# A change to a kernel

A Trainium2 kernel in Tile. Each change is traced through the code before it is run; then its result is given, and at the end why.

## The inputs

From the reference program:

~~~python
D_MODEL = 1024
BATCH = 1
SEQ = 1024
DEPTH = 1
GRID_W = 64
CTX_LEN = 256
N_Q_HEADS = 8
N_KV_HEADS = 2
HEAD_DIM = 64
GROUP = N_Q_HEADS // N_KV_HEADS
ATTN_DIM = N_Q_HEADS * HEAD_DIM
KV_DIM = N_KV_HEADS * HEAD_DIM
CONV_DIM = D_MODEL - ATTN_DIM
MIX_DIM = ATTN_DIM + CONV_DIM
CONV_K = 3
OFF_K = ATTN_DIM
OFF_V = OFF_K + KV_DIM
OFF_B = OFF_V + KV_DIM
OFF_C = OFF_B + CONV_DIM
OFF_U = OFF_C + CONV_DIM
MIX_IN_DIM = OFF_U + CONV_DIM
D_FF = 2816
N_MOD = 9
ROPE_THETA = 10000.0
Q_BLOCK = 128
ATTN_SCALE = HEAD_DIM ** -0.5
EPS = 1e-6
kernel_name = "hybrid_dit_attn_shortconv_macaron"
_drawn_inputs = setup_inputs
def setup_inputs(seed: int = 0) -> dict:
    key = jax.random.key(seed)
    ks = jax.random.split(key, 24)
    f32 = jnp.float32
    nrm = lambda k, shape, s: jax.random.normal(k, shape, f32) * s
    gain = lambda k, shape: 1.0 + 0.05 * jax.random.normal(k, shape, f32)
    return {
        "x": nrm(ks[0], (BATCH, SEQ, D_MODEL), 1.0),
        "c": nrm(ks[1], (BATCH, D_MODEL), 1.0),
        "ctx": nrm(ks[2], (BATCH, CTX_LEN, D_MODEL), 1.0),
        "c_ctx": nrm(ks[3], (D_MODEL,), 1.0),
        "w_ada": nrm(ks[4], (DEPTH, D_MODEL, N_MOD * D_MODEL), 0.5 * D_MODEL ** -0.5),
        "b_ada": nrm(ks[5], (DEPTH, N_MOD * D_MODEL), 0.02),
        "norm_ffn1": gain(ks[6], (DEPTH, D_MODEL)),
        "w_ffn1_in": nrm(ks[7], (DEPTH, D_MODEL, 2 * D_FF), D_MODEL ** -0.5),
        "w_ffn1_out": nrm(ks[8], (DEPTH, D_FF, D_MODEL), D_FF ** -0.5),
        "norm_mix": gain(ks[9], (DEPTH, D_MODEL)),
        "w_mix_in": nrm(ks[10], (DEPTH, D_MODEL, MIX_IN_DIM), D_MODEL ** -0.5),
        "q_norm": gain(ks[11], (DEPTH, HEAD_DIM)),
        "k_norm": gain(ks[12], (DEPTH, HEAD_DIM)),
        "conv_w": nrm(ks[13], (DEPTH, CONV_K, CONV_DIM), CONV_K ** -0.5),
        "attn_out_norm": gain(ks[14], (DEPTH, ATTN_DIM)),
        "conv_out_norm": gain(ks[15], (DEPTH, CONV_DIM)),
        "w_mix_out": nrm(ks[16], (DEPTH, MIX_DIM, D_MODEL), MIX_DIM ** -0.5),
        "norm_ffn2": gain(ks[17], (DEPTH, D_MODEL)),
        "w_ffn2_in": nrm(ks[18], (DEPTH, D_MODEL, 2 * D_FF), D_MODEL ** -0.5),
        "w_ffn2_out": nrm(ks[19], (DEPTH, D_FF, D_MODEL), D_FF ** -0.5),
        "final_norm": gain(ks[20], (D_MODEL,)),
    }
def setup_inputs(seed=0):
    import zlib
    import numpy as np
    out = dict(_drawn_inputs(seed))
    spreads = {}
    factors = {'ctx': 3.343,
     'norm_ffn1': 7.09,
     'norm_mix': 3.115,
     'q_norm': 8.0,
     'k_norm': 8.0,
     'attn_out_norm': 26.546,
     'conv_out_norm': 24.854,
     'norm_ffn2': 7.902}
    for name, (base, spread) in spreads.items():
        noise = np.random.default_rng([zlib.crc32(name.encode()), seed]).standard_normal(out[name].shape)
        drawn = base * np.exp(spread * noise) if base else spread * noise
        out[name] = __import__('jax').numpy.asarray(drawn.astype(out[name].dtype))
    for name, factor in factors.items():
        out[name] = (out[name] * factor).astype(out[name].dtype)
    return out
~~~

## The kernel

This version passes the check below.

~~~python
from contextlib import ExitStack
import concourse.bass as bass
from concourse import mybir
from concourse._compat import with_exitstack
F32 = mybir.dt.float32
F32R = mybir.dt.float32r
AF = mybir.ActivationFunctionType
ALU = mybir.AluOpType
AX = mybir.AxisListType
P = 128
D = 1024
KD = D // P
SEQ = 1024
CTX = 256
DFF = 2816
NF = DFF // P
HD = 64
EPS = 1e-6
SCALE = HD ** -0.5
NKEY = SEQ + CTX
NKT = NKEY // P
@with_exitstack
def layer_kernel(
    ctx: ExitStack,
    tc,
    x_d,
    c_d,
    ctx_d,
    cctx_d,
    wada_d,
    bada_d,
    nf1_d,
    wi1_d,
    wo1_d,
    nmix_d,
    wmi_d,
    qn_d,
    kn_d,
    conv_d,
    an_d,
    cn_d,
    wmo_d,
    nf2_d,
    wi2_d,
    wo2_d,
    fin_d,
    const_d,
    rope_d,
    out_d,
):
    nc = tc.nc
    pe, act, dve, sp = nc.tensor, nc.scalar, nc.vector, nc.sync
    base = ctx.enter_context(tc.tile_pool(name="base", bufs=1))
    wp = ctx.enter_context(tc.tile_pool(name="wp", bufs=1))
    tp = ctx.enter_context(tc.tile_pool(name="tp", bufs=1))
    def slot(tag, shape, dt, name):
        return base.tile(shape, dt, tag=tag, name=name)
    def t2(name, shape=None, dt=F32):
        return tp.tile(shape or [P, 512], dt, tag="t2", name=name, bufs=6)
    cst = base.tile([P, 148], F32, name="cst")
    sp.dma_start(cst, const_d)
    ident = cst[:, 0:128]
    ones1 = cst[:, 128:129]
    blk2 = cst[:, 130:132]
    epst = base.tile([P, 1], F32, name="epst")
    dve.memset(epst, EPS)
    oh = base.tile([P, 4, 4], F32R, name="oh")
    ohf = cst[:, 132:148].rearrange("p (a b) -> p a b", a=4)
    act.copy(oh, ohf)
    rows = tp.tile([P, P], F32, tag="t2", name="rows", bufs=6)
    crow = tp.tile([16, P], F32, tag="t2", name="crow", bufs=6)
    sp.dma_start(crow[0:8, :], c_d.rearrange("o (a b) -> (o a) b", b=P))
    sp.dma_start(crow[8:16, :], cctx_d.rearrange("(a b) -> a b", b=P))
    dve.memset(rows, 0.0)
    r0 = 0
    off = {}
    for nm, ap, n in (
        ("b", bada_d, 72), ("nf1", nf1_d, 8), ("nmix", nmix_d, 8), ("nf2", nf2_d, 8),
        ("fin", fin_d, 8), ("an", an_d, 4), ("cn", cn_d, 4),
    ):
        src = ap.rearrange("o (a b) -> (o a) b", b=P) if nm != "fin" else ap.rearrange("(a b) -> a b", b=P)
        sp.dma_start(rows[r0:r0 + n, :], src)
        off[nm] = r0
        r0 += n
    sp.dma_start(rows[r0:r0 + 12, :], conv_d.rearrange("t (a b) -> (t a) b", b=P))
    off["cw"] = r0
    r0 += 12
    for nm, ap in (("qn", qn_d), ("kn", kn_d)):
        sp.dma_start(rows[r0:r0 + 1, 0:64], ap)
        sp.dma_start(rows[r0:r0 + 1, 64:128], ap)
        off[nm] = r0
        r0 += 1
    cols = base.tile([P, P], F32, name="cols")
    cs = base.tile([P, 2, 8], F32, name="cs")
    mod = base.tile([P, 2, 9, 8], F32, name="mod")
    amod = base.tile([P, 2, 3, 8], F32, name="amod")
    qgain = base.tile([P, 1], F32, name="qgain")
    def col(nm, i=0, n=1):
        return cols[:, off[nm] + i:off[nm] + i + n]
    xs_d = [tc.dram_tile([P, KD, 512], F32, name=f"xs{b}") for b in range(2)]
    psum = ctx.enter_context(tc.tile_pool(name="ps", bufs=1, space=bass.MemoryType.PSUM))
    psbufs = {"in": 4, "o": 3, "m": 1}
    def ps(tag, shape, name):
        return psum.tile(shape, F32, tag=tag, name=name, bufs=psbufs[tag])
    pt0 = ps("m", [P, 16], "pt0")
    pe.transpose(pt0, crow[0:16, :], ident[0:16, 0:16])
    act.activation(cs.rearrange("p a b -> p (a b)"), pt0, AF.Silu)
    pt1 = ps("m", [P, P], "pt1")
    pe.transpose(pt1, rows, ident)
    dve.tensor_copy(cols, pt1)
    dve.tensor_scalar(qgain, col("qn"), SCALE, None, op0=ALU.mult)
    def raw(name):
        return wp.tile([P, 1024], F32, tag="raw", name=name, bufs=3)
    def finish_mod(j, ms):
        for m in ms:
            if m in (1, 4, 7):
                i = (1, 4, 7).index(m)
                nm = ("nf1", "nmix", "nf2")[i]
                dve.scalar_tensor_tensor(amod[:, j, i, :], mod[:, j, m, :], 1.0, col(nm, 0, 8),
                                         op0=ALU.add, op1=ALU.mult)
            if m in (2, 8):
                dve.tensor_scalar(mod[:, j, m, :], mod[:, j, m, :], 0.5, None, op0=ALU.mult)
    def ada_head_steps():
        pm = [ps("in", [2, 512], f"pm{i}") for i in range(4)]
        for k in range(KD):
            for m in range(2):
                w = raw("wa")
                sp.dma_start(w, wada_d[k * P:(k + 1) * P, m * D:(m + 1) * D])
                for hh in range(2):
                    pe.matmul(pm[2 * m + hh], cs[:, :, k], w[:, hh * 512:(hh + 1) * 512],
                              start=(k == 0), stop=(k == KD - 1))
            yield
        mrow = slot("A3", [2, 4, 512], F32, "mrow")
        for i in range(4):
            act.copy(mrow[:, i, :], pm[i])
        pc = ps("m", [P, 2, 8, 2], "pc")
        for m in range(2):
            for d in range(8):
                pe.transpose(pc[:, m, d, :], mrow[:, 2 * m + d // 4, (d % 4) * P:(d % 4 + 1) * P],
                             ident[0:2, 0:2])
        for j in range(2):
            dve.tensor_tensor(mod[:, j, 0:2, :], pc[:, :, :, j],
                              col("b", 0, 16).rearrange("p (m d) -> p m d", m=2), op=ALU.add)
            finish_mod(j, (0, 1))
        yield
    def ada_steps(pairs):
        n = len(pairs)
        acc = slot("A2", [P, n, 1024], F32, "acc")
        for m in sorted(set(m for _, m in pairs)):
            idx = [i for i, (_, mm) in enumerate(pairs) if mm == m]
            for k in range(KD):
                w = raw("wa")
                sp.dma_start(w, wada_d[k * P:(k + 1) * P, m * D:(m + 1) * D])
                for i in idx:
                    j = pairs[i][0]
                    if k == 0:
                        dve.tensor_scalar(acc[:, i, :], w, cs[:, j, k:k + 1], None, op0=ALU.mult)
                    else:
                        dve.scalar_tensor_tensor(acc[:, i, :], w, cs[:, j, k:k + 1], acc[:, i, :],
                                                 op0=ALU.mult, op1=ALU.add)
                yield
        rowt = slot("A3", [n, 2, 512], F32, "rowt")
        for hh in range(2):
            pr = ps("m", [n, 512], "pr")
            for i in range(n):
                hi = t2("ahi", dt=F32R)
                lo = t2("alo", dt=F32R)
                a = acc[:, i, hh * 512:(hh + 1) * 512]
                act.copy(hi, a)
                dve.tensor_tensor(lo, a, hi.bitcast(F32), op=ALU.subtract)
                pe.matmul(pr, oh[:, i, 0:n], hi, start=(i == 0), stop=False)
                pe.matmul(pr, oh[:, i, 0:n], lo, start=False, stop=(i == n - 1))
            act.copy(rowt[:, hh, :], pr)
            yield
        pc = ps("m", [P, 8, n], "pc2")
        for d in range(8):
            pe.transpose(pc[:, d, :], rowt[:, d // 4, (d % 4) * P:(d % 4 + 1) * P], ident[0:n, 0:n])
        for i, (j, m) in enumerate(pairs):
            dve.tensor_tensor(mod[:, j, m, :], pc[:, :, i], col("b", 8 * m, 8), op=ALU.add)
        for i, (j, m) in enumerate(pairs):
            finish_mod(j, (m,))
        yield
    class Blk:
        pass
    def mkblk(name, N, j, t0, xtags, htags):
        b = Blk()
        b.name, b.N, b.j, b.t0, b.htags = name, N, j, t0, htags
        if len(xtags) == 2:
            b.x = [slot(t, [P, 4, N], F32, f"x_{name}") for t in xtags]
        else:
            t = slot(xtags[0], [P, 8, N], F32, f"x_{name}")
            b.x = [t[:, 0:4, :], t[:, 4:8, :]]
        return b
    def xd(b, d):
        return b.x[d // 4][:, d % 4, :]
    def load_x(b, src):
        for t in range(b.N // P):
            xt = tp.tile([P, 1024], F32, tag="hh", name="xtok", bufs=2)
            sp.dma_start(xt, src[t * P:(t + 1) * P, :])
            for half in range(2):
                pt = ps("o", [P, 4, P], "ptx")
                for d in range(4):
                    pe.transpose(pt[:, d, :], xt[:, (half * 4 + d) * P:(half * 4 + d + 1) * P], ident)
                act.copy(b.x[half][:, :, t * P:(t + 1) * P], pt)
            yield
    def rstd_bcast(s, N, nfeat, name):
        nt = N // P
        ss = ps("m", [P, nt], "ss")
        for t in range(nt):
            pe.matmul(ss[:, t:t + 1], s[:, t * P:(t + 1) * P], ones1, start=True, stop=True)
        sd = tp.tile([P, nt], F32, tag="sd", name="sd", bufs=2)
        act.activation(sd, ss, AF.Sqrt, scale=1.0 / nfeat, bias=epst)
        rs = tp.tile([P, nt], F32, tag="rs", name="rs", bufs=2)
        dve.reciprocal(rs, sd)
        rb = ps("m", [P, N], "rb")
        for t in range(nt):
            pe.matmul(rb[:, t * P:(t + 1) * P], rs[:, t:t + 1].to_broadcast([P, P]), ident,
                      start=True, stop=True)
        r = tp.tile([P, N], F32, tag="rbs", name="rbs", bufs=1)
        act.copy(r, rb)
        return r
    def sumsq(chunks, N):
        s = t2("ssum", [P, N])
        act.activation(s, chunks[0], AF.Square)
        for ch in chunks[1:]:
            q = t2("sq", [P, N])
            act.activation(q, ch, AF.Square)
            dve.tensor_tensor(s, s, q, op=ALU.add)
        return s
    def split_h(b, dt_name):
        hi = slot(b.htags[0], [P, KD, b.N], F32R, f"h{b.name}h")
        lo = slot(b.htags[1], [P, KD, b.N], F32R, f"h{b.name}l")
        return hi, lo
    def norm_mod_steps(b, which):
        N = b.N
        s = t2("ssum", [P, N])
        act.activation(s, xd(b, 0), AF.Square)
        for d in range(1, KD):
            q = t2("sq", [P, N])
            act.activation(q, xd(b, d), AF.Square)
            dve.tensor_tensor(s, s, q, op=ALU.add)
            if d % 2 == 1:
                yield
        r = rstd_bcast(s, N, D, b.name)
        yield
        hi, lo = split_h(b, "h")
        sh = (0, 3, 6)[which]
        for d in range(KD):
            t = t2("nt", [P, N])
            dve.scalar_tensor_tensor(t, xd(b, d), amod[:, b.j, which, d:d + 1], r,
                                     op0=ALU.mult, op1=ALU.mult)
            bias = mod[:, b.j, sh, d:d + 1]
            act.activation(hi[:, d, :], t, AF.Identity, bias=bias)
            dve.scalar_tensor_tensor(lo[:, d, :], t, bias, hi[:, d, :].bitcast(F32),
                                     op0=ALU.add, op1=ALU.subtract)
            if d % 2 == 1:
                yield
        b.h = (hi, lo)
        yield
    def norm_mod(b, which):
        for _ in norm_mod_steps(b, which):
            pass
    def wunit(src, shape3, name):
        r = raw("wr")
        rv = r.rearrange("p (a b) -> p a b", a=shape3) if shape3 else r
        sp.dma_start(rv, src)
        w = wp.tile([P, 2, 1024], F32R, tag="wu", name=name, bufs=5)
        act.copy(w[:, 0, :], r)
        dve.tensor_tensor(w[:, 1, :], r, w[:, 0, :].bitcast(F32), op=ALU.subtract)
        return w
    def wcols(w_d, c0, name):
        return wunit(w_d[:, c0:c0 + P].rearrange("(k p) c -> p k c", p=P), KD, name)
    def wrows(w_d, r0, name):
        return wunit(w_d[r0:r0 + P, :], None, name)
    def proj(pt, w, b):
        hi, lo = b.h
        for k in range(KD):
            wh = w[:, 0, k * P:(k + 1) * P]
            wl = w[:, 1, k * P:(k + 1) * P]
            pe.matmul(pt, wh, hi[:, k, :], start=(k == 0), stop=False)
            pe.matmul(pt, wh, lo[:, k, :], start=False, stop=False)
            pe.matmul(pt, wl, hi[:, k, :], start=False, stop=(k == KD - 1))
    class FFN:
        def __init__(self, blocks, wi, wo, gm):
            self.blocks, self.wi, self.wo, self.gm = blocks, wi, wo, gm
            self.T = sum(b.N for b in blocks)
            self.offs = {}
            o = 0
            for b in blocks:
                self.offs[b.name] = o
                o += b.N
            self.st = [dict() for _ in range(NF)]
        def load(self, f):
            st = self.st[f]
            if "g" not in st:
                st["g"] = wcols(self.wi, f * P, "wg")
                st["u"] = wcols(self.wi, DFF + f * P, "wu_")
        def load_o(self, f):
            self.st[f]["o"] = wrows(self.wo, f * P, "wo")
        def gate(self, f, b):
            st = self.st[f]
            if "hh" not in st:
                st["hh"] = tp.tile([P, 2, self.T], F32R, tag="hh", name="hh", bufs=2)
            st["pg" + b.name] = ps("in", [P, b.N], "pg")
            proj(st["pg" + b.name], st["g"], b)
        def up(self, f, b):
            st = self.st[f]
            pu = ps("in", [P, b.N], "pu")
            proj(pu, st["u"], b)
            hh, o = st["hh"], self.offs[b.name]
            sg = t2("sg", [P, b.N])
            act.activation(sg, st["pg" + b.name], AF.Silu)
            dve.tensor_tensor(sg, sg, pu, op=ALU.mult)
            act.copy(hh[:, 0, o:o + b.N], sg)
            dve.tensor_tensor(hh[:, 1, o:o + b.N], sg, hh[:, 0, o:o + b.N].bitcast(F32), op=ALU.subtract)
        def out(self, f, b, d, c0=0, n=None):
            st = self.st[f]
            n = n or b.N
            w, hh, o = st["o"], st["hh"], self.offs[b.name] + c0
            po = ps("o", [P, n], "po")
            wh = w[:, 0, d * P:(d + 1) * P]
            wl = w[:, 1, d * P:(d + 1) * P]
            pe.matmul(po, wh, hh[:, 0, o:o + n], start=True, stop=False)
            pe.matmul(po, wh, hh[:, 1, o:o + n], start=False, stop=False)
            pe.matmul(po, wl, hh[:, 0, o:o + n], start=False, stop=True)
            xv = xd(b, d)[:, c0:c0 + n]
            dve.scalar_tensor_tensor(xv, po, mod[:, b.j, self.gm, d:d + 1], xv, op0=ALU.mult, op1=ALU.add)
        def run(self, side=None, first_split=False, tail=None):
            blocks = self.blocks
            for f in range(NF):
                self.load(f)
                if f == 0 and first_split:
                    self.load(1)
                    for b in blocks:
                        for ff in range(2):
                            self.gate(ff, b)
                            self.up(ff, b)
                    groups = []
                elif f == 1 and first_split:
                    groups = []
                elif f == NF - 1 and tail is not None:
                    tail(f)
                    return
                else:
                    groups = [(k, b) for b in blocks for k in (self.gate, self.up)]
                chunks = [(b, d) for b in blocks for d in range(KD)] if f > 0 else []
                ng = max(len(groups), 1)
                per = -(-len(chunks) // ng)
                for i in range(ng):
                    if groups:
                        groups[i][0](f, groups[i][1])
                    for b, d in chunks[i * per:(i + 1) * per]:
                        self.out(f - 1, b, d)
                self.load_o(f)
                if side is not None:
                    side(f)
            for b in blocks:
                for d in range(KD):
                    self.out(NF - 1, b, d)
    def adv(gen, n=1):
        for _ in range(n):
            if next(gen, "end") == "end":
                return False
        return True
    L0 = mkblk("0", 512, 0, 0, ("X0a", "X0b"), ("A0", "A1"))
    L1 = mkblk("1", 512, 0, 512, ("X1a", "X1b"), ("A2", "A3"))
    CX = mkblk("c", 256, 1, 1024, ("XCa", "XCb"), ("HC0", "HC1"))
    gx0 = load_x(L0, x_d[0:512])
    gxc = load_x(CX, ctx_d)
    ga = ada_head_steps()
    for k in range(KD):
        adv(ga)
        if k < 4:
            adv(gx0)
    adv(gx0, 9)
    adv(ga, 9)
    norm_mod(L0, 0)
    adv(gxc, 9)
    norm_mod(CX, 0)
    gens = [
        ada_steps([(0, 2), (1, 2)]),
        load_x(L1, x_d[512:1024]),
        ada_steps([(0, 3), (0, 4), (1, 3), (1, 4)]),
        ada_steps([(0, 5), (0, 6), (0, 7), (0, 8)]),
    ]
    def side_a(f):
        n = 11 if f == 0 else 3
        for _ in range(n):
            while gens and not adv(gens[0]):
                gens.pop(0)
        if f == NF - 1:
            while gens:
                if not adv(gens[0]):
                    gens.pop(0)
            norm_mod(L1, 0)
    FFN([L0, CX], wi1_d, wo1_d, 2).run(side_a, first_split=True)
    kst_cc = []
    v_c = base.tile([P, 2, 2, P], F32R, name="v_c")
    def qk_raw(pt, N, gain, dst, ss):
        act.activation(dst, pt, AF.Identity, scale=gain)
        sq = t2("qsq", [P, N])
        act.activation(sq, pt, AF.Square)
        for t in range(N // P):
            pe.matmul(ss[:, t, :], sq[:, t * P:(t + 1) * P], blk2, start=True, stop=True)
    def qk_rs(ss, nt, name):
        n = nt * 2
        sd = tp.tile([P, 32], F32, tag="sd", name=name + "sd", bufs=2)
        act.activation(sd[:, 0:n], ss.rearrange("p a b -> p (a b)"), AF.Sqrt, scale=1.0 / HD, bias=epst)
        rs = tp.tile([P, 32], F32, tag="rs", name=name + "rs", bufs=2)
        dve.reciprocal(rs[:, 0:n], sd[:, 0:n])
        return rs[:, 0:n].rearrange("p (a b) -> p a b", b=2)
    def qk_scale(g, N, rs, tabs, dst):
        nt = N // P
        rx = t2("rx", [P, nt, 2, HD])
        dve.tensor_copy(rx, rs.unsqueeze(3).to_broadcast([P, nt, 2, HD]))
        rb = ps("o", [P, N], "qrb")
        for t in range(nt):
            pe.matmul(rb[:, t * P:(t + 1) * P], rx[:, t].rearrange("p a b -> p (a b)"), ident,
                      start=True, stop=True)
        if tabs is not None:
            ct, st = tabs
            sw = t2("qsw", [P, N])
            gp = g.rearrange("(a b) n -> a b n", b=2)
            wp_ = sw.rearrange("(a b) n -> a b n", b=2)
            sp.dma_start(wp_[:, 0, :], gp[:, 1, :])
            sp.dma_start(wp_[:, 1, :], gp[:, 0, :])
            dve.tensor_tensor(g, g, ct, op=ALU.mult)
            dve.tensor_tensor(sw, sw, st, op=ALU.mult)
            dve.tensor_tensor(g, g, sw, op=ALU.add)
        dve.tensor_tensor(dst, g, rb, op=ALU.mult)
    def expand_k(kf, kst, c0, N):
        for g in range(2):
            src = kf[g * HD:(g + 1) * HD, :]
            hi0 = kst[g][g * HD:(g + 1) * HD, 0, c0:c0 + N]
            for r in range(2):
                act.copy(kst[g][r * HD:(r + 1) * HD, 0, c0:c0 + N], src)
            for r in range(2):
                dve.tensor_tensor(kst[g][r * HD:(r + 1) * HD, 1, c0:c0 + N], src, hi0.bitcast(F32),
                                  op=ALU.subtract)
    def make_v(pt, N, vt, t0):
        vf = t2("vf", [P, N])
        act.copy(vf, pt)
        nt = N // P
        pv = ps("o", [P, nt, P], "pvt")
        for t in range(nt):
            pe.transpose(pv[:, t, :], vf[:, t * P:(t + 1) * P], ident)
        for g in range(2):
            src = pv[:, :, g * HD:(g + 1) * HD]
            hi = vt[:, t0:t0 + nt, g, 0:HD]
            act.copy(hi, src)
            dve.tensor_tensor(vt[:, t0:t0 + nt, g, HD:P], src, hi.bitcast(F32), op=ALU.subtract)
    def ctx_kv():
        kt_ = slot("XCb", [P, 2, 2, CTX], F32R, "kstc")
        kst_cc.extend([kt_[:, 0], kt_[:, 1]])
        kst_c = kst_cc
        w = wcols(wmi_d, 512, "wk")
        pt = ps("in", [P, CTX], "pk")
        proj(pt, w, CX)
        kf = t2("kfc", [P, CTX])
        ss = ps("m", [P, 2, 2], "kss")
        qk_raw(pt, CTX, col("kn"), kf, ss)
        qk_scale(kf, CTX, qk_rs(ss, 2, "kc"), None, kf)
        expand_k(kf, kst_c, 0, CTX)
        w = wcols(wmi_d, 640, "wv")
        pt = ps("in", [P, CTX], "pv")
        proj(pt, w, CX)
        make_v(pt, CTX, v_c, 0)
    def spill(b, i):
        for h in range(2):
            sp.dma_start(xs_d[i][:, 4 * h:4 * h + 4, :], b.x[h])
    gens_b = [norm_mod_steps(CX, 1), norm_mod_steps(L0, 1)]
    kv_done = []
    def side_b(f):
        if f >= 1:
            for _ in range(2):
                if gens_b and not adv(gens_b[0]):
                    gens_b.pop(0)
                    if len(gens_b) == 1:
                        ctx_kv()
                    else:
                        spill(L0, 0)
    FFN([L1], wi1_d, wo1_d, 2).run(side_b)
    assert not gens_b
    norm_mod(L1, 1)
    spill(L1, 1)
    cu = [slot(f"HC{i}", [P, 2, SEQ + 2], F32, f"cu{i}") for i in range(2)]
    for i in range(2):
        dve.memset(cu[i][:, :, 0:1], 0.0)
        dve.memset(cu[i][:, :, SEQ + 1:SEQ + 2], 0.0)
    sT = [None, None]
    def cu_proj(b, j):
        w = wcols(wmi_d, 1280 + j * P, "wc")
        pc = ps("in", [P, 512], "pcc")
        proj(pc, w, b)
        ct = t2("cgate")
        act.copy(ct, pc)
        w = wcols(wmi_d, 1792 + j * P, "wuu")
        pu = ps("in", [P, 512], "puu")
        proj(pu, w, b)
        dve.tensor_tensor(cu[j // 2][:, j % 2, 1 + b.t0:1 + b.t0 + 512], ct, pu, op=ALU.mult)
    def b_proj(b, j):
        w = wcols(wmi_d, 768 + j * P, "wb")
        pb = ps("in", [P, 512], "pbb")
        proj(pb, w, b)
        return pb
    def conv_do(i, j, dst):
        t0 = 512 * i
        z = cu[j // 2][:, j % 2, :]
        dve.tensor_scalar(dst, z[:, t0:t0 + 512], col("cw", j), None, op0=ALU.mult)
        dve.scalar_tensor_tensor(dst, z[:, t0 + 1:t0 + 513], col("cw", 4 + j), dst,
                                 op0=ALU.mult, op1=ALU.add)
        dve.scalar_tensor_tensor(dst, z[:, t0 + 2:t0 + 514], col("cw", 8 + j), dst,
                                 op0=ALU.mult, op1=ALU.add)
    tabs = {}
    def btabs(i):
        if i not in tabs:
            tabs[i] = slot("XCa", [P, 2, 512], F32, "tabs")
            sp.dma_start(tabs[i], rope_d[:, :, 512 * i:512 * i + 512])
        return tabs[i][:, 0, :], tabs[i][:, 1, :]
    def k_proj(b, i, dst):
        w = wcols(wmi_d, 512, "wk")
        pt = ps("in", [P, 512], "pk")
        proj(pt, w, b)
        ss = ps("m", [P, 4, 2], "kss")
        qk_raw(pt, 512, col("kn"), dst, ss)
        qk_scale(dst, 512, qk_rs(ss, 4, "k"), btabs(i), dst)
    def v_proj(b, i, vt):
        w = wcols(wmi_d, 640, "wv")
        pt = ps("in", [P, 512], "pv")
        proj(pt, w, b)
        make_v(pt, 512, vt, 4 * i)
    def q_proj(b, i, qf):
        ss = ps("m", [P, 16, 2], "qss")
        for t in range(4):
            w = wcols(wmi_d, t * P, "wq")
            pt = ps("in", [P, 512], "pq")
            proj(pt, w, b)
            qk_raw(pt, 512, qgain, qf[:, t, :], ss[:, 4 * t:4 * t + 4, :])
        return qk_rs(ss, 16, "q")
    def q_rope(i, qf, rs, t):
        qk_scale(qf[:, t, :], 512, rs[:, 4 * t:4 * t + 4, :], btabs(i), qf[:, t, :])
    def expand_q(qf, qst, t):
        e, o = qst[:, 2 * t, :], qst[:, 2 * t + 1, :]
        act.copy(e[0:64, :], qf[0:64, :])
        act.copy(o[64:128, :], qf[64:128, :])
        dve.tensor_tensor(e[64:128, :], qf[0:64, :], e[0:64, :].bitcast(F32), op=ALU.subtract)
        dve.tensor_tensor(o[0:64, :], qf[64:128, :], o[64:128, :].bitcast(F32), op=ALU.subtract)
    sT[0] = tp.tile([P, 4, 512], F32, tag="hh", name="sT0", bufs=2)
    for j in range(4):
        cu_proj(L0, j)
        act.copy(sT[0][:, j, :], b_proj(L0, j))
    q0 = slot("X0a", [P, 4, 512], F32, "q0")
    rs0 = q_proj(L0, 0, q0)
    k0 = slot("X1b", [P, 512], F32, "k0")
    v_l = slot("X1a", [P, 8, 2, P], F32R, "v_l")
    k_proj(L0, 0, k0)
    v_proj(L0, 0, v_l)
    qst = [slot(f"A{i}", [P, 8, 512], F32R, f"qst{i}") for i in range(2)]
    sT[1] = tp.tile([P, 4, 512], F32, tag="hh", name="sT1", bufs=2)
    for j in range(4):
        q_rope(0, q0, rs0, j)
        cu_proj(L1, j)
        expand_q(q0[:, j, :], qst[0], j)
        t = t2("cv")
        conv_do(0, j, t)
        dve.tensor_tensor(sT[0][:, j, :], sT[0][:, j, :], t, op=ALU.mult)
        conv_do(1, j, sT[1][:, j, :])
    q1 = slot("X0b", [P, 4, 512], F32, "q1")
    rs1 = q_proj(L1, 1, q1)
    k1 = t2("k1")
    k_proj(L1, 1, k1)
    kst = [slot(f"HC{g}", [P, 2, SEQ], F32R, f"kst{g}") for g in range(2)]
    expand_k(k0, kst, 0, 512)
    expand_k(k1, kst, 512, 512)
    v_proj(L1, 1, v_l)
    for j in range(4):
        pb = b_proj(L1, j)
        dve.tensor_tensor(sT[1][:, j, :], sT[1][:, j, :], pb, op=ALU.mult)
        if j < 3:
            q_rope(1, q1, rs1, j)
            expand_q(q1[:, j, :], qst[1], j)
    aT = [slot(f"X0{'ab'[i]}", [P, 4, 512], F32, f"aT{i}") for i in range(2)]
    KTS = ((0, 1, 2), (3, 4), (5, 6, 7), (8, 9))
    def soft(qt, g, h, pdst, rsum):
        i, qc = qt // 4, (qt % 4) * P
        q = qst[i][:, 4 * g + h, qc:qc + P]
        mx = tp.tile([P, 3], F32, tag="mx", name="mx", bufs=4)
        sp_ = []
        for c in range(3):
            n = 512 if c < 2 else CTX
            t = ps("in", [P, n], "s_")
            sp_.append(t)
            for r in range(2):
                ks = kst[g][:, r, c * 512:(c + 1) * 512] if c < 2 else kst_cc[g][:, r, :]
                pe.matmul(t, q, ks, start=(r == 0), stop=(r == 1))
            dve.tensor_reduce(mx[:, c:c + 1], t, axis=AX.X, op=ALU.max)
        nm = tp.tile([P, 1], F32, tag="nm", name="nm", bufs=4)
        dve.tensor_reduce(nm, mx, axis=AX.X, op=ALU.max, negate=True)
        for c in range(3):
            n = 512 if c < 2 else CTX
            act.activation(pdst[:, c * 512:c * 512 + n], sp_[c], AF.Exp, bias=nm,
                           accum_out=rsum[:, h, c:c + 1])
    def tp_t(ptiles, kt):
        pt = ps("o", [P, 4, P], "pT")
        for h in range(4):
            pe.transpose(pt[:, h, :], ptiles[h][:, kt * P:(kt + 1) * P], ident)
        hi = t2("pth", dt=F32R)
        lo = t2("ptl", dt=F32R)
        ptf = pt.rearrange("p a b -> p (a b)")
        act.copy(hi, ptf)
        dve.tensor_tensor(lo, ptf, hi.bitcast(F32), op=ALU.subtract)
        return hi, lo
    def tp_v(g, pv, kt, hl):
        v = v_l[:, kt, g, :] if kt < 8 else v_c[:, kt - 8, g, :]
        pe.matmul(pv, v, hl[0], start=(kt == 0), stop=False)
        pe.matmul(pv, v, hl[1], start=False, stop=(kt == NKT - 1))
    def attn_end(qt, g, pv, rsum):
        i, qc = qt // 4, (qt % 4) * P
        rt = tp.tile([P, 4], F32, tag="rt", name="rt", bufs=2)
        dve.tensor_reduce(rt, rsum, axis=AX.X, op=ALU.add)
        rr = tp.tile([P, 4], F32, tag="rr", name="rr", bufs=2)
        dve.reciprocal(rr, rt)
        rx = t2("rx", [P, 4, HD])
        act.copy(rx, rr.unsqueeze(2).to_broadcast([P, 4, HD]))
        rbp = ps("o", [P, 2, P], "rbp")
        for e in range(2):
            pe.matmul(rbp[:, e, :], rx[:, 2 * e:2 * e + 2].rearrange("p a b -> p (a b)"), ident,
                      start=True, stop=True)
        tm = t2("atm", [HD, 4, P])
        pvv = pv.rearrange("p (a b) -> p a b", a=4)
        act.copy(tm, pvv[HD:P])
        dst = aT[i][:, 2 * g:2 * g + 2, qc:qc + P]
        for e in range(2):
            dve.tensor_tensor(dst[e * HD:(e + 1) * HD], pvv[0:HD, e::2, :], tm[:, e::2, :], op=ALU.add)
        dve.tensor_tensor(dst, dst, rbp, op=ALU.mult)
    def back(prev, kts):
        qt, g, ptiles, rsum, st = prev
        if "pv" not in st:
            st["pv"] = ps("m", [P, 512], "pvo")
        for kt in kts:
            hl = tp_t(ptiles, kt)
            if "pend" in st:
                tp_v(g, st["pv"], *st["pend"])
            st["pend"] = (kt, hl)
        if kts[-1] == NKT - 1:
            tp_v(g, st["pv"], *st["pend"])
            attn_end(qt, g, st["pv"], rsum)
    prev = None
    for gi in range(16):
        qt, g = gi // 2, gi % 2
        big = slot(("A2", "A3")[gi % 2], [P, 3, 1280], F32, "pbig")
        sm = wp.tile([P, 1280], F32, tag="wu", name="psm", bufs=5)
        ptiles = [big[:, 0, :], big[:, 1, :], big[:, 2, :], sm]
        rsum = tp.tile([P, 4, 3], F32, tag="rsum", name="rsum", bufs=3)
        for h in range(4):
            soft(qt, g, h, ptiles[h], rsum)
            if gi == 0 and h == 0:
                q_rope(1, q1, rs1, 3)
                expand_q(q1[:, 3, :], qst[1], 3)
            if prev is not None:
                back(prev, KTS[h])
        prev = (qt, g, ptiles, rsum, {})
    for h in range(4):
        back(prev, KTS[h])
    def mix_norm(i, tags):
        hi = slot(tags[0], [P, KD, 512], F32R, f"mh{i}")
        lo = slot(tags[1], [P, KD, 512], F32R, f"ml{i}")
        for src, o, nm in ((aT[i], 0, "an"), (sT[i], 4, "cn")):
            s = sumsq([src[:, j, :] for j in range(4)], 512)
            r = rstd_bcast(s, 512, 512, "m")
            for j in range(4):
                t = t2("mt")
                dve.scalar_tensor_tensor(t, src[:, j, :], col(nm, j), r, op0=ALU.mult, op1=ALU.mult)
                act.copy(hi[:, o + j, :], t)
                dve.tensor_tensor(lo[:, o + j, :], t, hi[:, o + j, :].bitcast(F32), op=ALU.subtract)
        return hi, lo
    def reload(b, i, tags):
        b.x = [slot(t, [P, 4, 512], F32, f"x_{b.name}") for t in tags]
        for h in range(2):
            sp.dma_start(b.x[h], xs_d[i][:, 4 * h:4 * h + 4, :])
    def mix_out(b):
        for d in range(KD):
            w = wcols(wmo_d, d * P, "wmo")
            po = ps("o", [P, 512], "pmo")
            proj(po, w, b)
            dve.scalar_tensor_tensor(xd(b, d), po, mod[:, 0, 5, d:d + 1], xd(b, d),
                                     op0=ALU.mult, op1=ALU.add)
    reload(L0, 0, ("X1a", "X1b"))
    L0.h = mix_norm(0, ("A2", "A3"))
    L1.h = mix_norm(1, ("A0", "A1"))
    reload(L1, 1, ("X0a", "X0b"))
    F2 = FFN([L0, L1], wi2_d, wo2_d, 8)
    mix_out(L0)
    L0.htags = ("A2", "A3")
    L1.htags = ("A0", "A1")
    mix_out(L1)
    F2.load(0)
    norm_mod(L0, 2)
    norm_mod(L1, 2)
    dg = slot("XCa", [P, KD, P], F32, "dg")
    for d in range(KD):
        act.activation(dg[:, d, :], ident, AF.Copy, scale=col("fin", d))
    def final(b, c0, n):
        nt = n // P
        s = sumsq([xd(b, d)[:, c0:c0 + n] for d in range(KD)], n)
        ss = ps("m", [P, nt], "fss")
        for t in range(nt):
            pe.matmul(ss[:, t:t + 1], s[:, t * P:(t + 1) * P], ones1, start=True, stop=True)
        sd = tp.tile([P, nt], F32, tag="sd", name="fsd", bufs=2)
        act.activation(sd, ss, AF.Sqrt, scale=1.0 / D, bias=epst)
        rs = tp.tile([P, nt], F32, tag="rs", name="frs", bufs=2)
        dve.reciprocal(rs, sd)
        for t in range(nt):
            ot = wp.tile([P, 1024], F32, tag="wu", name="ot", bufs=5)
            c = c0 + t * P
            for half in range(2):
                pt = ps("in", [P, 4, P], "pto")
                for d in range(4):
                    pe.matmul(pt[:, d, :], b.x[half][:, d, c:c + P], dg[:, 4 * half + d, :],
                              start=True, stop=True)
                o = ot[:, half * 512:(half + 1) * 512]
                pf = pt.rearrange("p a b -> p (a b)")
                if half == 0:
                    act.activation(o, pf, AF.Copy, scale=rs[:, t:t + 1])
                else:
                    dve.tensor_scalar(o, pf, rs[:, t:t + 1], None, op0=ALU.mult)
            sp.dma_start(out_d[b.t0 + c:b.t0 + c + P, :], ot)
    def tail(f):
        F2.gate(f, L0)
        F2.up(f, L0)
        F2.load_o(f)
        for d in range(KD):
            F2.out(f - 1, L0, d)
        F2.gate(f, L1)
        for d in range(KD):
            F2.out(f, L0, d)
        F2.up(f, L1)
        final(L0, 0, 512)
        for d in range(KD):
            F2.out(f - 1, L1, d)
        for c0 in (0, 256):
            for d in range(KD):
                F2.out(f, L1, d, c0, 256)
            final(L1, c0, 256)
    F2.run(None, first_split=True, tail=tail)
_INS = ['x', 'c', 'ctx', 'c_ctx', 'w_ada', 'b_ada', 'norm_ffn1', 'w_ffn1_in', 'w_ffn1_out', 'norm_mix',
        'w_mix_in', 'q_norm', 'k_norm', 'conv_w', 'attn_out_norm', 'conv_out_norm', 'w_mix_out',
        'norm_ffn2', 'w_ffn2_in', 'w_ffn2_out', 'final_norm']
_SQUEEZE = {'x', 'ctx', 'w_ada', 'w_ffn1_in', 'w_ffn1_out', 'w_mix_in', 'conv_w', 'w_mix_out',
            'w_ffn2_in', 'w_ffn2_out'}
def _constants():
    import numpy as np
    cst = np.zeros((P, 148), np.float32)
    cst[:, 0:128] = np.eye(P, dtype=np.float32)
    cst[:, 128] = 1.0
    cst[0:64, 130] = 1.0
    cst[64:128, 131] = 1.0
    for i in range(4):
        cst[:, 132 + 4 * i + i] = 1.0
    n_freq = HD // 4
    inv = (np.float32(10000.0) ** (-np.arange(n_freq, dtype=np.float32) / np.float32(n_freq))).astype(np.float32)
    t = np.arange(SEQ)
    row = (t // 64).astype(np.float32)
    colu = (t % 64).astype(np.float32)
    ang = np.concatenate([row[:, None] * inv, colu[:, None] * inv], axis=-1)
    cos, sin = np.cos(ang), np.sin(ang)
    rope = np.zeros((P, 2, SEQ), np.float32)
    for p in range(P):
        i = (p % HD) // 2
        rope[p, 0] = cos[:, i]
        rope[p, 1] = sin[:, i] if p % 2 else -sin[:, i]
    return cst, rope
def _build(arrays):
    import numpy as np
    import concourse.bacc as bacc
    import concourse.tile as tile
    nc = bacc.Bacc("TRN2", target_bir_lowering=False, num_devices=1)
    args = [nc.dram_tensor(n, a.shape, mybir.dt.from_np(a.dtype), kind="ExternalInput").ap()
            for n, a in arrays.items()]
    out = nc.dram_tensor("out_0_dram", (SEQ, D), F32, kind="ExternalOutput").ap()
    with tile.TileContext(nc) as tc:
        layer_kernel(tc, *args, out)
    return nc
def _arrays(inputs):
    import numpy as np
    arrays = {}
    for name in _INS:
        a = np.ascontiguousarray(np.asarray(inputs[name]))
        if name in _SQUEEZE:
            a = a.reshape(a.shape[1:])
        arrays[f"in_{name}_dram"] = a
    cst, rope = _constants()
    arrays["in_const_dram"] = cst
    arrays["in_rope_dram"] = rope
    return arrays
def kernel(**inputs):
    from concourse.bass_utils import run_bass_kernel_spmd as run
    arrays = _arrays(inputs)
    nc = _build(arrays)
    r = run(nc, [arrays], core_ids=[0])
    return r.results[0]["out_0_dram"].reshape(1, SEQ, D)
~~~

## The check

Each version is built for the chip and then run in the instruction-level simulator with its race detector on. The run must end, and the outputs must be finite and agree with the reference within bounds. A version can fail by a data race, a semaphore race, a deadlock, NaN or inf, wrong values, a read of memory that it has not written, or a refusal by the build. The simulator fills memory that was never written with NaN and refuses most reads of bytes that still belong to an earlier tile. Tile gives a tile its slot at its first write; tiles of one tag take their slots in the order in which the code first writes them, while other ready work may be reordered; a deadlock over slots is found when the kernel is built.

## Change 1, to the kernel above

~~~diff
--- before.py
+++ after.py
@@ -573,12 +573,14 @@
     expand_k(k0, kst, 0, 512)
     expand_k(k1, kst, 512, 512)
     v_proj(L1, 1, v_l)
-    for j in range(4):
+    def b1(j):
         pb = b_proj(L1, j)
         dve.tensor_tensor(sT[1][:, j, :], sT[1][:, j, :], pb, op=ALU.mult)
-        if j < 3:
-            q_rope(1, q1, rs1, j)
-            expand_q(q1[:, j, :], qst[1], j)
+    def q1_rope(j):
+        q_rope(1, q1, rs1, j)
+        expand_q(q1[:, j, :], qst[1], j)
+    b1(0)
+    q1_rope(0)
     aT = [slot(f"X0{'ab'[i]}", [P, 4, 512], F32, f"aT{i}") for i in range(2)]
     KTS = ((0, 1, 2), (3, 4), (5, 6, 7), (8, 9))
     def soft(qt, g, h, pdst, rsum):
@@ -645,27 +647,10 @@
         if kts[-1] == NKT - 1:
             tp_v(g, st["pv"], *st["pend"])
             attn_end(qt, g, st["pv"], rsum)
-    prev = None
-    for gi in range(16):
-        qt, g = gi // 2, gi % 2
-        big = slot(("A2", "A3")[gi % 2], [P, 3, 1280], F32, "pbig")
-        sm = wp.tile([P, 1280], F32, tag="wu", name="psm", bufs=5)
-        ptiles = [big[:, 0, :], big[:, 1, :], big[:, 2, :], sm]
-        rsum = tp.tile([P, 4, 3], F32, tag="rsum", name="rsum", bufs=3)
-        for h in range(4):
-            soft(qt, g, h, ptiles[h], rsum)
-            if gi == 0 and h == 0:
-                q_rope(1, q1, rs1, 3)
-                expand_q(q1[:, 3, :], qst[1], 3)
-            if prev is not None:
-                back(prev, KTS[h])
-        prev = (qt, g, ptiles, rsum, {})
-    for h in range(4):
-        back(prev, KTS[h])
     def mix_norm(i, tags):
         hi = slot(tags[0], [P, KD, 512], F32R, f"mh{i}")
         lo = slot(tags[1], [P, KD, 512], F32R, f"ml{i}")
-        for src, o, nm in ((aT[i], 0, "an"), (sT[i], 4, "cn")):
+        for src, o, nm in ((sT[i], 4, "cn"), (aT[i], 0, "an")):
             s = sumsq([src[:, j, :] for j in range(4)], 512)
             r = rstd_bcast(s, 512, 512, "m")
             for j in range(4):
@@ -678,24 +663,44 @@
         b.x = [slot(t, [P, 4, 512], F32, f"x_{b.name}") for t in tags]
         for h in range(2):
             sp.dma_start(b.x[h], xs_d[i][:, 4 * h:4 * h + 4, :])
-    def mix_out(b):
-        for d in range(KD):
-            w = wcols(wmo_d, d * P, "wmo")
-            po = ps("o", [P, 512], "pmo")
-            proj(po, w, b)
-            dve.scalar_tensor_tensor(xd(b, d), po, mod[:, 0, 5, d:d + 1], xd(b, d),
-                                     op0=ALU.mult, op1=ALU.add)
-    reload(L0, 0, ("X1a", "X1b"))
-    L0.h = mix_norm(0, ("A2", "A3"))
-    L1.h = mix_norm(1, ("A0", "A1"))
-    reload(L1, 1, ("X0a", "X0b"))
+    def mix_out(b, d):
+        w = wcols(wmo_d, d * P, "wmo")
+        po = ps("in", [P, 512], "pmo")
+        proj(po, w, b)
+        dve.scalar_tensor_tensor(xd(b, d), po, mod[:, 0, 5, d:d + 1], xd(b, d),
+                                 op0=ALU.mult, op1=ALU.add)
+    prev = None
+    for gi in range(16):
+        qt, g = gi // 2, gi % 2
+        big = slot(("A2", "A3")[gi % 2], [P, 3, 1280], F32, "pbig")
+        sm = wp.tile([P, 1280], F32, tag="wu", name="psm", bufs=5)
+        ptiles = [big[:, 0, :], big[:, 1, :], big[:, 2, :], sm]
+        rsum = tp.tile([P, 4, 3], F32, tag="rsum", name="rsum", bufs=3)
+        for h in range(4):
+            soft(qt, g, h, ptiles[h], rsum)
+            if gi == 0 and h < 3:
+                b1(h + 1)
+                q1_rope(h + 1)
+            if prev is not None:
+                back(prev, KTS[h])
+        prev = (qt, g, ptiles, rsum, {})
+    L0.h = mix_norm(0, ("A0", "A2"))
+    reload(L0, 0, ("X1b", "X0a"))
+    for h in range(4):
+        back(prev, KTS[h])
+        mix_out(L0, 2 * h)
+        mix_out(L0, 2 * h + 1)
+    L1.h = mix_norm(1, ("A1", "A3"))
+    reload(L1, 1, ("X1a", "X0b"))
     F2 = FFN([L0, L1], wi2_d, wo2_d, 8)
-    mix_out(L0)
-    L0.htags = ("A2", "A3")
-    L1.htags = ("A0", "A1")
-    mix_out(L1)
+    L0.htags = ("A0", "A2")
+    L1.htags = ("A1", "A3")
+    gn = norm_mod_steps(L0, 2)
+    for d in range(KD):
+        mix_out(L1, d)
+        adv(gn, 2)
     F2.load(0)
-    norm_mod(L0, 2)
+    adv(gn, 99)
     norm_mod(L1, 2)
     dg = slot("XCa", [P, KD, P], F32, "dg")
     for d in range(KD):
~~~

### Trace

1. Hunks in order.
 - Hunk 1: the four-trip loop over `b_proj(L1, j)` becomes functions `b1(j)` and `q1_rope(j)`. Only `b1(0)` and `q1_rope(0)` are called there. Touches `sT[1]`, `q1`, `qst[1]`, tags "wu", "raw", PSUM "in" and "o", and L1's h pair.
 - Hunk 2: the attention loop is taken out of its place; `mix_norm` handles `sT` before `aT`.
 - Hunk 3: `mix_out` takes one `d` and uses PSUM "in" instead of "o". The attention loop returns, with `b1(h + 1)` and `q1_rope(h + 1)` after `soft` for gi = 0, h = 0, 1, 2. `mix_norm(0, ("A0", "A2"))` and `reload(L0, 0, ("X1b", "X0a"))` move before the last `back` calls; `mix_out(L0, ...)` is interleaved with them. L1 uses A1/A3 and X1a/X0b. The second norm of L0 is stepped between `mix_out(L1, d)` calls.

2. Hunk 1: which bytes does `b1` read? `b_proj` calls `proj(pb, w, b)`, which starts with `hi, lo = b.h` and reads `hi[:, k, :]` and `lo[:, k, :]` for k = 0..7. For L1, `b.h` was set by `norm_mod(L1, 1)`, through `split_h`, which takes `b.htags[0]` and `b.htags[1]`. The constructor `mkblk("1", 512, 0, 512, ("X1a", "X1b"), ("A2", "A3"))` gives A2 and A3, and nothing reassigns `L1.htags` or `L1.h` before the attention loop. So `h1h` sits in A2 and `h1l` in A3, 8*512*4 = 16384 bytes per partition each. The pool `base` has `bufs=1`, so each tag has exactly one slot.

3. Who takes A2 next? In the loop, gi = 0 evaluates `slot(("A2", "A3")[gi % 2], [P, 3, 1280], F32, "pbig")`, so tag A2. The tile() call reserves nothing; the first write does. That write is in `soft(0, 0, 0, ptiles[0], rsum)`: `act.activation(pdst[:, c * 512:c * 512 + n], sp_[c], AF.Exp, ...)` with c = 0, `ptiles[0] = big[:, 0, :]`. It needs the slot of `h1h`, which is released only after all of its readers.
 Before the change all four `b_proj(L1, j)` came before this write. Now the readers `b1(1)`, `b1(2)` and `b1(3)` are written after it.

4. Question: can reordering save this, by running the three `b1` calls ahead of the blocked Exp? Only ready work may pass, and tiles of one tag keep their order. PSUM tag "in" has 4 buffers.
 - `soft` h = 0 writes three `s_` tiles (512, 512, 256 columns). Three "in" slots are held, since their Exp readers are all writes to `pbig`, which has no slot.
 - `b1(1)`: its weight tile "wu" comes ahead of `psm`, whose first write is at h = 3, so it is obtainable. `pb` takes the fourth "in" slot; the proj runs, the multiplication into `sT[1][:, 1, :]` reads it, and the slot is free again.
 - `q1_rope(1)` uses "o" and t2 only, so it can run.
 - `soft` h = 1: `s_` c = 0 takes the fourth slot. Its reader writes `big[:, 1, :]`, the same unplaced tile. `s_` c = 1 now finds no "in" slot.
 - `b1(2)`: its `pb` is a tile of "in" coming after `s_` c = 1 and c = 2 of h = 1, so it cannot be first written before them.

5. Closing the circle: `s_` c = 1 of h = 1 needs an "in" slot; those are held until the Exp instructions of h = 0 (or of h = 1, c = 0) run; those need A2; A2 needs the release of `h1h`; that release needs `b1(2)` and `b1(3)`; `b1(2)` needs an "in" slot behind `s_` c = 1. No instruction outside this ring frees anything in it: the other users of "in", earlier projections such as `pb` of `b1(0)`, are already finished, and `prev` is None, so no `back` takes part. It does not depend on timing. This is a finding: a cycle over slots.

6. Could the conflict instead appear as a read of another tile's bytes? `b1(2)` would have to read A2 after `pbig` has been placed there. The placement waits for all accessors of `h1h`, among them those reads, so the placement does not occur first. The stop precedes any such read.

7. Remaining places of the loop. `b1(3)` and `q1_rope(3)` at h = 2 would give `qst[1]` and `sT[1]` all their columns before their readers: `soft` reads `qst[i]` with i = 1 only from qt = 4, and `mix_norm(1)` comes later. The data order is right; only the storage order is wrong. `aT[1]` takes X0b, where `q1` lies, with a first write in `attn_end` for qt = 4, long after `q1_rope(3)`.

8. `mix_norm(0, ("A0", "A2"))` after gi = 15: A0 held `qst[0]`, last read at qt = 3. A2 held the `pbig` of gi = 14, whose last transposes are in `back(prev, KTS[3])` at gi = 15. The remaining `prev` is gi = 15 in A3, which is untouched. `aT[0]` is complete after qt = 3's `attn_end`, in gi = 8. Nothing wrong here.

9. PSUM "m" has one buffer. `rstd_bcast` takes `ss` then `rb`, both consumed before `back` first writes `pvo` for gi = 15; the `pvo` of gi = 14 ended in `attn_end` at gi = 15. In the interleave, `mix_out` uses only "in", so nothing asks for "m" while `pvo` is open. `psm` holds one of five "wu" slots; weights rotate through four. `pend` holds two of six t2 slots, and `mix_out` takes none. That interleave is sound.

10. `reload(L0, 0, ("X1b", "X0a"))`: X1b held `k0`, read last by `expand_k(k0, ...)`; X0a holds `aT[0]`, whose readers in `mix_norm(0)` are emitted earlier. X1a (`v_l`) is taken by `reload(L1, ...)` only after the last `tp_v`. L0's new h pair in A0/A2 for the second norm is first written by `adv(gn, 2)` in the `mix_out(L1, d)` loop, after every `mix_out(L0, d)` has been emitted. `sumsq` by `norm_mod_steps` reads `xd(L0, d)` after its updates. The order is right.

11. Weighing: the later rearrangement holds up; the first trip of the attention loop does not. `pbig` for gi = 0 wants A2 while `b1(2)` and `b1(3)` still need L1's normalised input there, and four "in" slots cannot carry the three softmax tiles per head far enough to let those calls through. The expected result is a deadlock over slots, found while the kernel is scheduled at build time, before any value is computed.

Verdict before the run: it deadlocks (chance of passing: 4 in 100).

### Result

The version deadlocked.

~~~text
DeadlockException: Deadlock detected!
Tile x_1_13318 (needed by I-13320, InstDMACopy from kernel.py::665) is waiting for a slot of tag 'X1a' of pool 'base' (bufs=1); all of that tag's slots are held by v_l_8761.
Tile wr_13004 (needed by I-13005, InstDMACopy from kernel.py::266) is waiting for a slot of tag 'raw' of pool 'wp' (bufs=3); all of that tag's slots are held by wr_12889, wr_12920, wr_12973.
Tile pbig_9543 (needed by I-9561, InstActivation from kernel.py::603) is waiting for a slot of tag 'A2' of pool 'base' (bufs=1); all of that tag's slots are held by h1h_8187.
Tile s__9618 (needed by I-9619, InstMatmult from kernel.py::597) is waiting for a slot of tag 'in' of pool 'ps' (bufs=4); all of that tag's slots are held by s__9547, s__9551, s__9555, s__9614.
If the tiles on a line above must be live at the same time, raise bufs= for their tag or give some of them another tag.
  line 804, in kernel: nc = _build(arrays)
  line 786, in _build: with tile.TileContext(nc) as tc:
~~~

## Trying a fix

Steps 3 to 5 found it: pbig_9543 waits for A2 behind h1h_8187, while s__9618 waits behind four `s_` tiles that the blocked `Exp` calls must free. All `b1` reads of `h1h` have to precede attention; the `q1_rope` calls need not.

~~~diff
--- before.py
+++ after.py
@@ -580,5 +580,6 @@
         q_rope(1, q1, rs1, j)
         expand_q(q1[:, j, :], qst[1], j)
-    b1(0)
+    for j in range(4):
+        b1(j)
     q1_rope(0)
     aT = [slot(f"X0{'ab'[i]}", [P, 4, 512], F32, f"aT{i}") for i in range(2)]
@@ -680,5 +681,4 @@
             soft(qt, g, h, ptiles[h], rsum)
             if gi == 0 and h < 3:
-                b1(h + 1)
                 q1_rope(h + 1)
             if prev is not None:
~~~

Every reader of `h1h` and `h1l` now comes before the first `s_` tile, so A2 can pass to `pbig`. Three ropes stay in the first trip; they need only `q1`, `rs1`, `tabs`, "o" and t2, and nothing else asks for tag "rs" before `mix_norm(0)`. The waits for X1a and "raw" should be downstream. The remaining risk is a second fault in the rearranged tail, whose slot turns all run forward in program order. Chance of passing: 92 in 100.

The patched version passed the check.

The run confirms that the cycle is gone and that no second fault followed; it passed in the simulator, not run on a chip. The patch cures the fault and gives up the projections `b1(1)` to `b1(3)` inside the first trip. "have to precede attention" is too strong: it is enough that they can still run before the first write into A2. Another tag for the `pbig` of gi = 0 would lift that wait too, if a free slot of its size can be found. "need only" omits `qst[1]`, which `expand_q` writes.

## Why change 1 failed

The check's description decides the case: a tile gets its slot at its first write, and tiles of one tag are first written in code order.

In the first kernel all four `b_proj(L1, j)` calls stood ahead of the attention loop. The Exp that first writes `pbig` therefore waited only on projections that could finish.

On a chip. The build stops while the instructions are being ordered, so no program exists and nothing reaches a chip.

The trace in hindsight. The forecast of a deadlock was right, and steps 3 to 5 decided it.

Step 10 is false in "`sumsq` by `norm_mod_steps`": that generator makes its own Square calls and never calls `sumsq`. Its ordering conclusion is unaffected.

The result settles the doubt of step 4, whether reordering could let `b1(2)` through. Steps 7 to 10 name no further fault, and a build that stopped could not test them. The patched version passed with the lines they discuss, except that `b1(3)` no longer runs at h = 2.

To carry over. When work is moved into a loop that reuses a single-slot tag, check that every reader of the tag's old tile can still run before the loop's first write to that tag. Count the PSUM slots that the blocked write's own inputs hold.
